# A change to a kernel

A Trainium2 kernel in Tile. Each change is traced through the code before it is run; then its result is given, and at the end why.

## The inputs

From the reference program:

~~~python
D_MODEL = 1024
BATCH = 1
SEQ = 256
DEPTH = 2
CHUNK = 64
N_MIXERS = 2
MIX_WIDTH = D_MODEL // 2
SGU_CHUNK = 128
SGU_HEADS = 4
SGU_HEAD_DIM = MIX_WIDTH // SGU_HEADS
CONV_WIDTH = 3
N_MEM = 256
XA_HEADS = 4
XA_HEAD_DIM = MIX_WIDTH // XA_HEADS
N_EXPERTS = 16
N_GROUPS = 4
GROUP_SIZE = N_EXPERTS // N_GROUPS
TOP_K = 2
D_EXPERT = D_MODEL // 2
N_A = (DEPTH + 1) // 2
N_B = DEPTH // 2
ALPHA = (2 * DEPTH) ** 0.25
BETA = (8 * DEPTH) ** -0.25
LN_EPS = 1e-5
H_A = 8
NOPE = 64
ROPE_D = 32
V_A = 64
Q_LORA = 256
KV_LORA = 128
W_A = H_A * V_A
H_B = 8
HD_B = 64
W_B = H_B * HD_B
H_C = 8
HD_C = 64
W_C = H_C * HD_C
DECAY_LORA = 64
AAA_LORA = 64
MV_LORA = 32
SHIFT_COLS = 3 * W_C + DECAY_LORA + AAA_LORA
ROPE_THETA = 10000.0
Q_BLOCK = 128
RWKV_DECAY_SCALE = 0.606531
GN_EPS = 64e-5
EPS = 1e-6
NEG_INF = -1e30
IN_SIZES = (Q_LORA, KV_LORA, ROPE_D, W_A,
            W_B, W_B, W_B, H_B, W_B,
            SHIFT_COLS, W_C,
            3 * D_MODEL)
IN_COLS = sum(IN_SIZES)
def setup_inputs(seed=0):
    out = dict(first_inputs(seed))
    for name, value in second_inputs(seed + 1).items():
        if name != "x":
            out[name + "_2"] = value
    return out
def setup_inputs(seed=0):
    import zlib
    import numpy as np
    out = dict(_drawn_inputs(seed))
    spreads = {}
    factors = {'sgu_ln_g': 3.352,
     'sgu_b': 2.82,
     'mla_qa_g_2': 8.0,
     'mla_kva_g_2': 8.0,
     'mla_q_g_2': 8.0,
     'mla_knope_g_2': 8.0,
     'mla_krope_g_2': 8.0,
     'fox_q_g_2': 8.0,
     'fox_k_g_2': 8.0,
     'rwkv_k_k_2': 4.502,
     'rwkv_lnx_g_2': 6.327,
     'rwkv_lnx_b_2': 6.379}
    for name, (base, spread) in spreads.items():
        noise = np.random.default_rng([zlib.crc32(name.encode()), seed]).standard_normal(out[name].shape)
        drawn = base * np.exp(spread * noise) if base else spread * noise
        out[name] = __import__('jax').numpy.asarray(drawn.astype(out[name].dtype))
    for name, factor in factors.items():
        out[name] = (out[name] * factor).astype(out[name].dtype)
    return out
~~~

## The kernel

This version passes the check below. Parts that the changes do not touch are left out, as marked.

~~~python
from contextlib import ExitStack
import numpy as np
import concourse.bass as bass
import concourse.tile as tile
from concourse import mybir
F32 = mybir.dt.float32
F32R = mybir.dt.float32r
I32 = mybir.dt.int32
AF = mybir.ActivationFunctionType
ALU = mybir.AluOpType
AX = mybir.AxisListType
PSUM = bass.MemoryType.PSUM
P = 128
S = 256
TT = 2
D = 1024
KD = 8
NE = 16
# ... lines 19 to 29 stand in the diff
    cols = {}
    cols["ident"] = (p[:, None] == q[None, :])
    cols["ustrict"] = (p[:, None] < q[None, :])
    cols["uincl"] = (p[:, None] <= q[None, :])
    cols["ones"] = np.ones((P, P))
    same = (p[:, None] // 64) == (q[None, :] // 64)
# ... lines 36 to 38 left out
    cols["causal"] = np.where(q[None, :] <= p[:, None], 0.0, -1e30)
# ... lines 40 to 43 left out
    cols["m_st"] = a[:, None] < b[None, :]
    cols["m_in"] = a[:, None] <= b[None, :]
    cols["m_d"] = (b[None, :] < a[:, None]) & blk
    cols["m_dt"] = (a[:, None] < b[None, :]) & blk
    cols["m_off"] = (b[None, :] // 8) < (a[:, None] // 8)
    cols["i64"] = a[:, None] == b[None, :]
# ... lines 50 to 52 left out
    inv = np.float32(10000.0) ** (-np.arange(0, 32, 2, dtype=np.float32) / np.float32(32))
    ang = np.arange(S, dtype=np.float32)[:, None] * inv[None, :].astype(np.float32)
    cols["cos"] = np.cos(ang).reshape(TT, P, 16).transpose(1, 0, 2).reshape(P, 32)
    cols["sin"] = np.sin(ang).reshape(TT, P, 16).transpose(1, 0, 2).reshape(P, 32)
    at, parts, n = {}, [], 0
    for k, v in cols.items():
        v = np.asarray(v, np.float32)
        at[k] = (n, v.shape[1])
        n += v.shape[1]
        parts.append(v)
# ... lines 63 to 82 left out
def layout(inputs):
# ... lines 84 to 111 left out
    wu = _kp(x["w_up"]).reshape(2, NE, P, 2, WSLOT).transpose(0, 1, 3, 2, 4)
# ... lines 113 to 137 left out
def run(gen):
    for _ in gen:
        pass
def lane(net, gen, arena, offset=0):
    while True:
        before, net.sl = net.sl, arena
        with net.tc.high_priority(offset=offset):
            end = next(gen, run) is run
        net.sl = before
        if end:
            return
        yield
def drive(main, *others):
    due = [0.0] * len(others)
    for _ in main:
        for i, (g, n) in enumerate(others):
            due[i] += n
            while due[i] >= 1:
# ... lines 156 to 165 stand in the diff
def chain(*gens):
    for g in gens:
        yield from g
class Slots:
    def __init__(self, groups):
        self.free = [(pool, f"{pre}{i}", size) for pool, pre, n, size in groups for i in range(n)]
        self.held = {}
        self.held_t = {}
    def give(self, pre, arenas):
        for pool, tag, size in [s for s in self.free if s[1].startswith(pre)]:
            arenas.pop(0).add(pool.tile([P, size // 4], F32, tag=tag, name=f"arena_{tag}"))
        self.free = [s for s in self.free if not s[1].startswith(pre)]
    def get(self, shape, dtype=F32, name="s"):
        n = int(np.prod(shape[1:])) * 4
        fit = [(s[2], i) for i, s in enumerate(self.free) if n <= s[2]]
        if not fit:
            raise RuntimeError(f"no slot for {name} {shape}: {[t.name for t in self.held_t.values()]}")
        s = self.free.pop(min(fit)[1])
        t = s[0].tile(shape, dtype, tag=s[1], name=f"{name}_{s[1]}")
        self.held[id(t)] = s
        self.held_t[id(t)] = t
        return t
    def put(self, *ts):
        for t in ts:
            del self.held_t[id(t)]
            self.free.append(self.held.pop(id(t)))
class Arena:
    owner = {}
    def __init__(self):
        self.segs, self.free, self.held, self.clock = [], [], {}, 0
        self.used = self.peak = 0
    def add(self, ap):
        self.segs.append(ap)
        self.free.append((len(self.segs) - 1, 0, ap.shape[1], 0))
    def get(self, shape, dtype=None, name=""):
        n = -(-int(np.prod(shape[1:])) // 16) * 16
        fit = [f for f in self.free if f[2] >= n]
        if not fit:
            raise RuntimeError(f"no room for {name} {shape}: {[h[1] for h in self.held.values()]}, "
                               f"free {sorted(f[2] for f in self.free)}")
        big = n >= 1024
        f = min(fit, key=lambda f: (f[2] != n, f[3] if f[2] == n else 0, f[2], f[1]))
        self.free.remove(f)
        seg, at, size, t = f
        if size > n:
            self.free.append((seg, at + n if big else at, size - n, t))
            at += 0 if big else size - n
        ap = self.segs[seg][:shape[0], at:at + int(np.prod(shape[1:]))]
        if len(shape) > 2:
            names = "abcdef"[:len(shape) - 1]
            ap = ap.rearrange(f"p ({' '.join(names)}) -> p {' '.join(names)}", **dict(zip(names, shape[1:])))
        self.held[id(ap)] = (ap, name, seg, at, n)
        self.owner[id(ap)] = self
        self.used += n
        self.peak = max(self.peak, self.used)
        return ap
    def room(self):
        return sum(f[2] for f in self.free if f[2] >= 1024)
    def put(self, *aps):
        for ap in aps:
            own = self.owner.pop(id(ap))
            if own is not self:
                own.owner[id(ap)] = own
                own.put(ap)
                continue
            _, _, seg, at, n = self.held.pop(id(ap))
            self.used -= n
            self.clock += 1
            t = self.clock
            for f in [f for f in self.free if f[0] == seg and (f[1] + f[2] == at or at + n == f[1])]:
# ... lines 236 to 241 stand in the diff
        self.next = 0
        self.live = {}
        self.heirs = []
        self.seen = []
    def load(self, key):
        ap = self.aps[key]
        t = self.slots.get([P, ap.shape[1]], F32, name="w")
        self.nc.sync.dma_start(out=t, in_=ap)
        self.live[key] = t
    def pump(self):
        while self.order and self.next < len(self.order) and self.slots.free:
            self.load(self.order[self.next])
            self.next += 1
    def get(self, key):
        self.pump()
        if not self.order and key not in self.live:
            self.load(key)
        self.seen.append(key)
        return self.live[key]
    def done(self, key):
        self.slots.put(self.live.pop(key))
# ... lines 263 to 265 left out
class Net:
    def __init__(self, ctx, tc, I, out, order=None, stop=None, dump=None):
        self.ctx, self.tc, self.nc, self.I, self.out = ctx, tc, tc.nc, I, out
        self.order, self.stop, self.dump = order, stop, dump or {}
        nc = self.nc
        self.cst = ctx.enter_context(tc.tile_pool(name="cst", bufs=1))
        self.wperm = ctx.enter_context(tc.tile_pool(name="wperm", bufs=1))
        self.hl = ctx.enter_context(tc.tile_pool(name="hl", bufs=2))
        self.c = self.cst.tile([P, CONSTS.shape[1]], F32, name="consts")
        self.pc = self.cst.tile([P, I["pcols"].shape[1]], F32, name="pcols")
        self.xres = self.cst.tile([P, TT, D], F32, name="xres")
    def C(self, name):
        a, n = CONST_AT[name]
        return self.c[:, a:a + n]
    def psum(self, tag="g", shape=(P, 512)):
        return self.ps.tile(list(shape), F32, tag=tag, name=f"ps_{tag}", bufs=self.banks[tag])
    def small(self, shape, name, dtype=F32):
        return self.sm.tile(shape, dtype, tag=name, name=name)
# ... lines 284 to 294 left out
        for _ in range(3):
# ... lines 296 to 301 left out
        self.nc.vector.tensor_tensor(lo, src, hi.bitcast(F32), op=ALU.subtract)
    def gemm(self, xh, xl, w, kt, n, ps, k0=0, first=True, last=True):
        nc = self.nc
        step = max(1, 1024 // n)
        for ka in range(0, kt, step):
            kn = min(step, kt - ka)
# ... lines 308 to 337 left out
    def split_feat(self, src, blocks, hi, lo, k0=0, gcol=None, tag="a"):
# ... lines 339 to 351 left out
        ps = self.psum(tag)
        self.nc.tensor.matmul(ps, self.C("ident")[:n, r:r + 1].to_broadcast([n, P]), tile_, start=True, stop=True)
        return ps
    def layer_norm(self, xs, n, g, b, outs, name):
        v = self.nc.vector
        nb = n // 512
        mv = self.small([P, TT, 2], name + "_mv")
# ... lines 359 to 366 left out
        for tt in range(TT):
            for h in range(nb):
                hs = slice(h * 512, h * 512 + 512)
# ... lines 370 to 374 left out
        nc, I, tc = self.nc, self.I, self.tc
# ... lines 376 to 428 left out
        nc, sl = self.nc, self.sl
        k_sb = sl.get([P, TT, 512], name="k_sb")
        for half, dst in ((0, k_sb), (1, self.vm)):
# ... lines 432 to 439 left out
    def attention(self, q, oh, ol):
        nc, sl = self.nc, self.sl
# ... lines 442 to 446 left out
        for hp in range(2):
            pT = sl.get([P, 2, TT, S], name="pT")
            for tt in range(TT):
# ... lines 450 to 453 left out
                mx = self.small([P, 2], "xa_mx")
# ... lines 455 to 478 left out
    def mixer(self, i, xh, xl):
        nc, sl = self.nc, self.sl
# ... lines 481 to 485 left out
        if i == 0:
            vv = sl.get([P, TT, 512], name="vv")
# ... lines 488 to 502 left out
            for tt in range(TT):
# ... lines 504 to 506 left out
                for h in range(4):
                    hs = slice(h * P, h * P + P)
# ... lines 509 to 514 left out
        else:
# ... lines 516 to 532 left out
            hp = sl.get([P, 4, S + 2], name="hp")
# ... lines 534 to 553 left out
    def out_norm(self, i, oh, ol):
        nc, sl = self.nc, self.sl
        x = self.xres
        for half in range(2):
            ps = [self.psum() for _ in range(TT)]
            run(self.gemm_stream(oh, ol, [("wout", i, half, j) for j in range(2)], ps))
            hs = slice(half * 512, half * 512 + 512)
# ... lines 561 to 585 left out
    def router(self, x1):
        nc, sl = self.nc, self.sl
# ... lines 588 to 633 left out
        rk = self.psum("a")
# ... lines 635 to 652 left out
    def overflow(self, i, x1, comb, slot, f):
        nc, tc, sl = self.nc, self.tc, self.sl
# ... lines 655 to 657 left out
        with tc.If(most > CAP):
# ... lines 659 to 667 left out
            with tc.For_i(0, NE, 1) as e:
# ... lines 669 to 702 left out
                for half in range(2):
                    hs = slice(half * 512, half * 512 + 512)
# ... lines 705 to 708 left out
    def moe(self, i, x1):
        nc, sl = self.nc, self.sl
# ... lines 711 to 716 left out
        for pr in range(NE // 2):
# ... lines 718 to 720 left out
            ea, eb = 2 * pr, 2 * pr + 1
# ... lines 722 to 784 left out
            for half in range(2):
                hs = slice(half * 512, half * 512 + 512)
# ... lines 787 to 794 left out
    def add_second(self, items, l):
        I = self.I
# ... lines 797 to 801 left out
        def proj(nm, h):
            n = {"wo2_": 2}.get(nm, 1)
            for j in range(n):
                items.append(((nm, l, h, j, "2"), I[f"{nm}{l}"][n * h + j]))
        win("r", "k", "v", "mix", "fq", "fk", "fv")
        items.append((("ws", l, "2"), I[f"win2s_{l}"]))
        win("gb")
        items.append((("uq", l, "2"), I[f"wuq_{l}"]))
        items.append((("ukv", l, "2"), I[f"wukv_{l}"]))
        win("ga", "gc")
        for x, (a, b) in zip("bac", ((2, 3), (0, 1), (4, 5))):
            for h, m in enumerate((a, b)):
# ... lines 814 to 817 left out
    def second_block(self):
        tc = self.tc
        with ExitStack() as ctx:
# ... lines 821 to 825 left out
            self.arenas = [Arena() for _ in range(4)]
            for a, n, name in zip(self.arenas, ARENAS, "rad", strict=False):
                a.add(b2.tile([P, n], F32, name=f"arena_{name}"))
            self.sl = self.arenas[0]
            self.sr = Arena()
            self.sr.add(b2.tile([P, 2048], F32R, name="arena_fr"))
            self.stream.heirs = [self.arenas[i] for i in HEIRS]
# ... lines 833 to 836 left out
                if self.stop == f"y_{l}":
                    return
    def bc_row(self, l, name):
        t = self.sl.get([P, 512], name=name)
# ... lines 841 to 846 stand in the diff
        self.busy = True
    def win_chunk(self, l, nm, evac):
        yield from self.turn()
        ps = [self.psum() for _ in range(TT)]
        yield from self.gemm_stream(self.hh, self.hlo, [("w", l, nm, j, "2") for j in range(2)], ps)
# ... lines 852 to 855 left out
    def layer2(self, l):
        nc, sl = self.nc, self.sl
# ... lines 858 to 860 left out
        self.sl = self.arenas[1]
        self.misc = self.bc_row(l, "misc")
        self.sl = sl
        hn = sl.get([P, TT, D], name="hn")
# ... lines 865 to 867 left out
        v.tensor_scalar(ss, ss, 1.0 / D, 1e-6, op0=ALU.mult, op1=ALU.add)
# ... lines 869 to 871 left out
        self.hh = self.b2.tile([P, KD, S], F32R, tag="hh", name="hh")
        self.hlo = self.b2.tile([P, KD, S], F32R, tag="hlo", name="hlo")
        self.split_feat(hn, KD, self.hh, self.hlo, gcol=16 + 11 * l)
        sl.put(hn)
# ... lines 876 to 887 stand in the diff
        sl.put(self.merged)
        for half in range(2):
            ps = [self.psum() for _ in range(TT)]
            run(self.gemm_stream(mh, ml, [("wo2_", l, half, j, "2") for j in range(2)], ps))
            hs = slice(half * 512, half * 512 + 512)
            for tt in range(TT):
                v.scalar_tensor_tensor(x[:, tt, hs], ps[tt], 0.5, x[:, tt, hs], op0=ALU.mult, op1=ALU.add)
    def dense(self, l):
        for br, gm in (("b", 2), ("c", 4), ("a", 0)):
# ... lines 897 to 903 stand in the diff
                sg.append(t)
            while br not in self.o:
                yield
            yield from self.project(l, br, self.o[br], g, sg)
    def project(self, l, br, o, g, sg):
        nc, sl = self.nc, self.sl
# ... lines 910 to 916 stand in the diff
        self.dumpit(f"o{br}_{l}", o)
        sl.put(g)
        while self.sr.held:
            yield
# ... lines 921 to 924 left out
        for half in range(2):
            t = sg[half]
            yield from self.turn()
            ps = [self.psum() for _ in range(TT)]
            yield from self.gemm_stream(oh, ol, [("wp" + br, l, half, 0, "2")], ps)
            hs = slice(half * 512, half * 512 + 512)
            for tt in range(TT):
                if first:
                    v.scalar_tensor_tensor(mg[:, tt, hs], t[:, tt], 1.0, ps[tt], op0=ALU.add, op1=ALU.mult)
                else:
                    v.scalar_tensor_tensor(t[:, tt], t[:, tt], 1.0, ps[tt], op0=ALU.add, op1=ALU.mult)
                    nc.gpsimd.tensor_tensor(mg[:, tt, hs], mg[:, tt, hs], t[:, tt], op=ALU.add)
            self.busy = False
            sl.put(t)
# ... lines 939 to 945 stand in the diff
        yield from self.win_chunk(l, nm, evac)
        return g
    def copy_chunk(self, l, nm):
        t = self.sl.get([P, TT, 512], name=nm)
        yield from self.win_chunk(l, nm, lambda tt, ps: self.nc.scalar.copy(t[:, tt], ps))
        return t
    def head_rsqrt(self, x, n, heads, name, mean=True):
        v = self.nc.vector
        ss = self.small([P, TT, heads], name + "_ss")
        for tt in range(TT):
            sq = self.sl.get([P, heads, n], name=name + "_sq")
            self.nc.gpsimd.tensor_tensor(sq, x[:, tt], x[:, tt], op=ALU.mult)
            v.tensor_reduce(ss[:, tt], sq, axis=AX.X, op=ALU.add)
# ... lines 959 to 965 left out
    def causal(self, q, k, vv, rows, scale, o):
        nc, sl = self.nc, self.sl
        v = nc.vector
        msk = self.C("causal")
        for hb in (0, 4):
            qT, kT = sl.get([rows, 4, S], name="qT"), sl.get([rows, 4, S], name="kT")
            for src, dst in ((q, qT), (k, kT)):
                self.to_feat(src[:, :, hb * rows:(hb + 4) * rows], 4,
                             lambda b0, nb, ps: nc.scalar.copy(dst[:, b0:b0 + nb], ps), rows=rows, tag="b")
                yield
            for tt in range(TT):
                nk = (tt + 1) * P
                hg = 512 // nk
                for h0 in range(0, 4, hg):
# ... lines 980 to 985 left out
                    mx = self.small([P, hg], f"at_mx{hg}")
# ... lines 987 to 1016 left out
    def fox_in(self, l):
        nc, sl = self.nc, self.sl
        v = nc.vector
        aug = self.aug = {}
        for nm in ("fq", "fk"):
# ... lines 1022 to 1037 left out
        ps = [self.psum() for _ in range(TT)]
# ... lines 1039 to 1047 left out
        ab = self.small([P, TT, 8], "ff_ab")
        v.scalar_tensor_tensor(ab, f, -1.0, f, op0=ALU.mult, op1=ALU.max)
        u = self.small([P, TT, 8], "ff_u")
        nc.scalar.activation(u, ab, AF.Exp, scale=-1.0)
# ... lines 1052 to 1055 left out
        v.tensor_tensor(ab, w2, w2, op=ALU.mult)
        v.tensor_scalar(u, ab, 1.0 / 17, None, op0=ALU.mult)
        for n in (15, 13, 11, 9, 7, 5, 3):
            v.scalar_tensor_tensor(u, u, 1.0 / n, ab, op0=ALU.add, op1=ALU.mult)
# ... lines 1060 to 1063 left out
        nc.tensor.matmul(cum[:, 0], self.C("uincl"), f[:, 0], start=True, stop=True)
        nc.tensor.matmul(cum[:, 1], self.C("ones"), f[:, 0], start=True, stop=False)
        nc.tensor.matmul(cum[:, 1], self.C("uincl"), f[:, 1], start=False, stop=True)
# ... lines 1067 to 1070 left out
    def fox(self, l):
        sl, aug, fv = self.sl, self.aug, self.fv
        o = sl.get([P, TT, 512], name="ob")
        yield from self.causal(*(aug[nm].rearrange("p t h d -> p t (h d)") for nm in ("fq", "fk")),
                               fv.rearrange("p t (h d) -> p t h d", h=8), 66, 1.0, o)
        sl.put(fv, aug["fq"], aug["fk"])
        self.o["b"] = o
    def rope(self, x, heads, name):
        v = self.nc.vector
        sh = [P, TT, heads, 16]
        cos = self.C("cos").rearrange("p (t d) -> p t d", t=TT)[:, :, None].to_broadcast(sh)
        sin = self.C("sin").rearrange("p (t d) -> p t d", t=TT)[:, :, None].to_broadcast(sh)
        a, b = x[:, :, :, :16], x[:, :, :, 16:]
        t = [self.sl.get(sh, name=f"{name}{i}") for i in range(4)]
        v.tensor_tensor(t[0], a, cos, op=ALU.mult)
        v.tensor_tensor(t[1], b, sin, op=ALU.mult)
        v.tensor_tensor(t[2], b, cos, op=ALU.mult)
        v.tensor_tensor(t[3], a, sin, op=ALU.mult)
# ... lines 1089 to 1095 stand in the diff
        ss = self.small([P, TT, 2], "c_ss")
        sq = sl.get([P, 256], name="c_sq")
        for tt in range(TT):
            nc.scalar.activation(sq, cx[:, tt, :256], AF.Square, accum_out=ss[:, tt, 0:1], scale=1.0 / 16)
            nc.scalar.activation(sq[:, :128], cx[:, tt, 256:], AF.Square, accum_out=ss[:, tt, 1:2],
# ... lines 1101 to 1108 left out
        while self.sr.held:
# ... lines 1110 to 1114 left out
        q = sl.get([P, TT, 8, 96], name="mq")
        qf = q.rearrange("p t h d -> p t (h d)")
        yield from self.turn()
        key = ("uq", l, "2")
        w = self.stream.get(key).rearrange("p (k n) -> p k n", n=768)
        for a, n in ((0, 512), (512, 256)):
            ps = [self.psum() for _ in range(TT)]
            yield from self.gemm(ch, cl, w[:, :, a:a + n], 2, n, ps)
# ... lines 1123 to 1129 stand in the diff
            ps = [self.psum() for _ in range(TT)]
            yield from self.gemm(ch, cl, w[:, :, a:a + 512], 1, 512, ps, k0=2)
            for tt in range(TT):
                p4 = ps[tt].rearrange("p (h d) -> p h d", h=4)
                h0 = a // 128
                nc.scalar.copy(kn[:, tt, h0:h0 + 4], p4[:, :, :64])
                v.tensor_copy(vv[:, tt, h0:h0 + 4], p4[:, :, 64:])
        self.stream.done(key)
        self.busy = False
        self.sr.put(ch, cl)
        r = self.head_rsqrt(q, 96, 8, "mq")
        v.tensor_tensor(q, q, r[:, :, :, None].to_broadcast([P, TT, 8, 96]), op=ALU.mult)
        nc.gpsimd.tensor_tensor(q, q, self.mcol("q_g")[:, None, None, :].to_broadcast([P, TT, 8, 96]), op=ALU.mult)
# ... lines 1143 to 1153 stand in the diff
        v.tensor_tensor(kr, kr, self.mcol("kr_g")[:, None, None, :].to_broadcast([P, TT, 1, 32]), op=ALU.mult)
# ... lines 1155 to 1162 stand in the diff
    def shift_mix(self, p, prev, mu, n, eng):
        nc = self.nc
        nc.vector.memset(prev[0:1, 0], 0.0)
        nc.gpsimd.dma_start(out=prev[1:P], in_=p[0:P - 1])
        nc.gpsimd.dma_start(out=prev[0:1, 1], in_=p[P - 1:P, 0])
        eng.tensor_tensor(prev, prev, p, op=ALU.subtract)
        eng.tensor_tensor(prev, prev, mu[:, None, :].to_broadcast([P, TT, n]), op=ALU.mult)
        eng.tensor_tensor(p, p, prev, op=ALU.add)
    def rwkv_in(self, l):
        nc, sl = self.nc, self.sl
        self.rk = {}
        for nm in ("r", "k", "v"):
            mu = self.bc_row(l, f"mu_{nm}")
            t = yield from self.copy_chunk(l, nm)
            prev = sl.get([P, TT, 512], name="prev")
            self.shift_mix(t, prev, mu, 512, nc.gpsimd if nm == "r" else nc.vector)
            sl.put(prev, mu)
            self.rk[nm] = t
        mx = sl.get([P, TT, 128], name="mx")
        self.cx = self.arenas[1].get([P, TT, 384], name="cx")
        def evac(tt, ps):
            nc.scalar.copy(mx[:, tt], ps[:, :128])
            nc.scalar.copy(self.cx[:, tt], ps[:, 128:])
        yield from self.win_chunk(l, "mix", evac)
        prev = sl.get([P, TT, 128], name="prev")
# ... lines 1188 to 1201 stand in the diff
    def rwkv_prep(self, l):
        nc, sl, rk = self.nc, self.sl, self.rk
        v, g = nc.vector, nc.gpsimd
        r, k, vv, mx = rk["r"], rk["k"], rk["v"], rk["mx"]
# ... lines 1206 to 1208 left out
        def row(name):
            t = self.bc_row(l, name)
            return t, t[:, None, :].to_broadcast(sh)
# ... lines 1212 to 1215 left out
        nc.scalar.activation(mx[:, :, :64], mx[:, :, :64], AF.Tanh)
        mxT = sl.get([P, 1, S], name="mxT")
        self.to_feat(mx, 1, lambda b0, nb, ps: nc.scalar.copy(mxT, ps))
        sl.put(mx)
        yield
        zw, a = big("zw"), big("aa")
        for t, base, nm in ((zw, 0, "w0"), (a, 64, "a0")):
            w0, _ = row(nm)
# ... lines 1224 to 1236 left out
        dp, dm, di, de = big("dp"), big("dm"), big("di"), big("de")
# ... lines 1238 to 1253 left out
        pcs = self.small([P, TT, 4, 2], "pcs")
# ... lines 1255 to 1265 left out
        km = big("km")
        v.scalar_tensor_tensor(km, a, -1.0, tb, op0=ALU.add, op1=ALU.mult)
        sl.put(t)
        v.scalar_tensor_tensor(km, km, 1.0, k, op0=ALU.add, op1=ALU.mult)
# ... lines 1270 to 1273 left out
        al = dm
# ... lines 1275 to 1278 left out
        g.tensor_tensor(bt, r, km, op=ALU.mult)
        g.tensor_tensor(bt, bt, tb, op=ALU.mult)
        sl.put(t)
        bonus = self.small([P, TT, 8], "bonus")
        v.tensor_reduce(bonus, h4(bt), axis=AX.X, op=ALU.add)
# ... lines 1284 to 1287 left out
        v.tensor_tensor(di, km, di, op=ALU.mult)
        ks = di
        yield
        fa = self.arenas[3]
        arF = fa.get([P, 4, 2, S], name="arF")
        bF, kF = fa.get([P, 4, S], name="bF"), fa.get([P, 4, S], name="kF")
        self.to_feat(al, 4, lambda b0, nb, ps: nc.scalar.copy(arF[:, b0:b0 + nb, 0], ps))
        yield
        self.to_feat(bs, 4, lambda b0, nb, ps: v.tensor_copy(bF[:, b0:b0 + nb], ps))
        yield
        self.to_feat(r, 4, lambda b0, nb, ps: nc.scalar.copy(arF[:, b0:b0 + nb, 1], ps))
        yield
# ... lines 1300 to 1328 stand in the diff
            gT, H, y0 = res[i]
            if q:
                ys = [self.psum("a")[:, :256].rearrange("p (j n) -> p j n", j=4) for _ in range(2)]
                cs = slice(64 * c, 64 * c + 64)
                for j in range(4):
                    for par in range(2):
                        hs = slice(64 * par, 64 * par + 64)
                        nc.tensor.matmul(ys[par][cs, j], arF[hs, j, 1, i * P + 64 * c:i * P + 64 * c + 64], st[hs, j], start=True, stop=True)
                yv = y0.rearrange("p (j r) n -> p r j n", r=2)
            if q < 3:
                if q:
                    sp = self.psum("a")[:, :256].rearrange("p (j n) -> p j n", j=4)
                    for j in range(4):
                        for par in range(2):
                            hs = slice(64 * par, 64 * par + 64)
                            nc.tensor.matmul(sp[hs, j], gT[hs, j, c], st[hs, j], start=True, stop=True)
                    new = self.small([P, 4, 64], "st")
                    v.tensor_tensor(new, sp, H[:, :, c], op=ALU.add)
                    st = new
                else:
                    st = H[:, :, 0]
            if q:
                for par in range(2):
                    v.tensor_tensor(yv[cs, par], yv[cs, par], ys[par][cs], op=ALU.add)
            yield
        sl.put(arF, res[0][0], res[0][1], res[1][0], res[1][1])
        y = sl.get([P, TT, 512], name="y")
        for tt in range(TT):
            g.tensor_copy(h4(y)[:, tt], res[tt][2])
            sl.put(res[tt][2])
        y4 = h4(y)
        mu = self.small([P, TT, 8], "gn_mu")
        v.tensor_reduce(mu, y4, axis=AX.X, op=ALU.add)
# ... lines 1362 to 1385 left out
    def value_mix(self, vv):
        nc, sl, I = self.nc, self.sl, self.I
# ... lines 1388 to 1393 left out
        self.to_feat(vv, 4, lambda b0, nb, ps: nc.scalar.copy(vT[:, b0:b0 + nb], ps))
        ps = self.psum("a")[:32, :S]
# ... lines 1396 to 1398 left out
        dT = sl.get([32, S], name="dT")
        nc.scalar.copy(dT, ps)
# ... lines 1401 to 1403 left out
        for tt in range(TT):
            ps = self.psum("a")
            nc.tensor.matmul(ps, dT[:, tt * P:tt * P + P], vu, start=True, stop=True)
            v.tensor_tensor(nu[:, tt], ps, v0, op=ALU.add)
        sl.put(dT, vu, v0)
        nc.scalar.activation(nu, nu, AF.Tanh, scale=0.5)
        df = self.vfirst
        v.tensor_tensor(df, df, vv, op=ALU.subtract)
        v.scalar_tensor_tensor(nu, nu, 1.0, df, op0=ALU.add, op1=ALU.mult)
# ... lines 1413 to 1456 stand in the diff
                nc.scalar.copy(o, ps)
# ... lines 1458 to 1550 stand in the diff
        def add(name, ap, keys):
            for j, key in enumerate(keys):
                items.append((key, ap[j]))
        def add_in(i, order):
            w = I["winb" if i else "wina"]
            for c in order:
                for j in range(2):
                    items.append((("win", i, c, j), w[2 * c + j]))
        def add2(nm, i, key=None):
            w = I[f"{nm}{i}"]
            for c in range(2):
                for j in range(2):
                    items.append(((nm, i, c, j), w[2 * c + j]))
        def add_moe(i, pairs):
            for pr in pairs:
                for s in range(6):
                    for e in (2 * pr, 2 * pr + 1):
                        items.append((("moe", i, e, s), I["moe"][i, e, s]))
# ... lines 1569 to 1593 left out
def plan(shapes):
    nc = new_core()
    I = {k: nc.dram_tensor(f"in_{k}_dram", s, F32, kind="ExternalInput").ap() for k, s in shapes.items()}
# ... lines 1597 to 1601 left out
def net(tc, I, out, stop=None, dump=None):
# ... lines 1603 to 1605 left out
def kernel(**inputs):
# ... lines 1607 to 1610 left out
    I = {k[3:-5]: nc.dram_tensor(k, a.shape, mybir.dt.from_np(a.dtype), kind="ExternalInput").ap()
# ... lines 1612 to 1618 left out
~~~

## The check

Each version is built for the chip and then run in the instruction-level simulator with its race detector on. The run must end, and the outputs must be finite and agree with the reference within bounds. A version can fail by a data race, a semaphore race, a deadlock, NaN or inf, wrong values, a read of memory that it has not written, or a refusal by the build. The simulator fills memory that was never written with NaN and refuses most reads of bytes that still belong to an earlier tile. Tile gives a tile its slot at its first write; tiles of one tag take their slots in the order in which the code first writes them, while other ready work may be reordered; a deadlock over slots is found when the kernel is built. The race detector takes semaphore waits and drains, with what follows from them, as order. Queue order serves between TensorE's matmuls and transposes, except in the row-tile case below; on another engine it does not order a compute instruction's write after an earlier compute instruction's read, whatever the distance. It also counts as data races, when nothing orders them, two engines on one PSUM bank and 32-partition quadrant, reads included; two matmuls from different row tiles of one tiling mode into one bank and quadrant; and two Pool instructions in which different Q7 cores both read or both write the same 16 partitions, the cores being counted from each operand's start partition. A wait on an engine's compute instruction covers its earlier compute instructions. Most reads of SBUF or PSUM bytes last written under another tensor's name are refused, padding included.

## Change 1, to the kernel above

~~~diff
--- before.py
+++ after.py
@@ -19,11 +19,12 @@
 CAP = 64
 ALPHA = 4.0 ** 0.25
 WSLOT = 2048
-ARENAS = 9216, 5376, 5120
+ARENAS = 13056, 5120, 1600
 HEIRS = 3, 3, 0, 1, 1
-R1, R2, R3, R4 = 5, 1.5, 1.5, 2
-PRIO_A = 100
-PRIO_R = 300
+R1, R2, R3, R4, R5 = 3, 1, 0.3, 1, 2
+PRIO_A = 0
+PRIO_R = 100
+PRIO_S = 100
 def _consts():
     p = np.arange(P)
     q = np.arange(P)
@@ -156,10 +157,12 @@
                 due[i] -= 1
                 next(g, None)
 def weave(*gens):
-    live = list(gens)
+    live = [[g, n, 0.0] for g, n in gens]
     while live:
         for item in list(live):
-            for _ in range(item[1]):
+            item[2] += item[1]
+            while item[2] >= 1:
+                item[2] -= 1
                 if next(item[0], run) is run:
                     live.remove(item)
                     break
@@ -236,6 +239,19 @@
                 self.free.remove(f)
                 at, n = min(at, f[1]), n + f[2]
             self.free.append((seg, at, n, t))
+class Either:
+    def __init__(self, *arenas):
+        self.arenas, self.open = arenas, False
+    def get(self, shape, dtype=None, name=""):
+        n = -(-int(np.prod(shape[1:])) // 16) * 16
+        for a in self.arenas[:None if self.open else 1]:
+            if any(f[2] >= n for f in a.free):
+                return a.get(shape, dtype, name)
+        raise RuntimeError(f"no room for {name} {shape}, open {self.open}: {[h[1] for a in self.arenas for h in a.held.values()]}")
+    def fits(self, n):
+        return any(f[2] >= n for a in self.arenas[:None if self.open else 1] for f in a.free)
+    def put(self, *aps):
+        self.arenas[0].put(*aps)
 class Stream:
     def __init__(self, nc, slots, aps, order):
         self.nc, self.slots, self.aps, self.order = nc, slots, aps, order
@@ -841,6 +857,10 @@
         r = ROWS2.index(name)
         self.nc.gpsimd.dma_start(out=t, in_=self.I[f"rows2_{l}"][r:r + 1, :].to_broadcast([P, 512]))
         return t
+    def claim(self, shape, name):
+        while not self.sl.fits(int(np.prod(shape[1:]))):
+            yield
+        return self.sl.get(shape, name=name)
     def turn(self):
         while self.busy:
             yield
@@ -876,12 +896,17 @@
         self.merged = None
         self.o = {}
         R, A, Dn, _ = self.arenas
-        att = lane(self, chain(self.fox_in(l), self.fox(l), self.mla(l)), A, PRIO_A)
-        dense = lane(self, self.dense(l), Dn)
+        ea, ed = Either(A, R), Either(Dn, R, A)
+        gates = self.gates = {}
+        ins = lane(self, chain(self.fox_in(l), self.mla_in(l)), ea, PRIO_A)
+        att = lane(self, chain(self.fox(l), self.mla(l)), ea, PRIO_A)
+        dense = lane(self, self.dense(l), ed)
         run(lane(self, self.rwkv_in(l), R))
-        drive(lane(self, self.rwkv_prep(l), R, PRIO_R), (att, R1))
-        drive(lane(self, self.rwkv(l), R, PRIO_R), (att, R2), (dense, R3))
-        weave((att, 1), (dense, R4))
+        drive(lane(self, self.rwkv_prep(l), R, PRIO_R), (ins, R1))
+        drive(lane(self, self.solves(l), R, PRIO_S), (ins, R2), (dense, R3))
+        run(ins)
+        ea.open = ed.open = True
+        weave((lane(self, self.rwkv_out(l), R, PRIO_R), 1), (att, R4), (dense, R5))
         sl.put(self.misc)
         mh, ml = (self.b2.tile([P, KD, S], F32R, tag=t, name=t) for t in ("hh", "hlo"))
         self.split_feat(self.merged, KD, mh, ml)
@@ -897,7 +922,7 @@
             g = yield from self.gate(l, "g" + br)
             sg = []
             for half in range(2):
-                t = self.sl.get([P, TT, 512], name="sg")
+                t = yield from self.claim([P, TT, 512], "sg")
                 def evac(tt, ps, t=t):
                     self.nc.scalar.activation(t[:, tt], ps, AF.Tanh, scale=0.5)
                 yield from self.win_chunk(l, f"m{gm + half}", evac)
@@ -910,7 +935,7 @@
         v = nc.vector
         first = self.merged is None
         if first:
-            self.merged = sl.get([P, TT, D], name="merged")
+            self.merged = yield from self.claim([P, TT, D], "merged")
         mg = self.merged
         for tt in range(TT):
             v.scalar_tensor_tensor(o[:, tt], o[:, tt], 0.5, g[:, tt], op0=ALU.mult, op1=ALU.mult)
@@ -939,7 +964,7 @@
             yield
         self.sr.put(oh, ol)
     def gate(self, l, nm):
-        g = self.sl.get([P, TT, 512], name=nm)
+        g = yield from self.claim([P, TT, 512], nm)
         def evac(tt, ps):
             self.nc.scalar.activation(g[:, tt], ps, AF.Tanh, scale=0.5)
             self.nc.vector.scalar_tensor_tensor(g[:, tt], g[:, tt], 1.0, ps, op0=ALU.add, op1=ALU.mult)
@@ -1089,7 +1114,7 @@
         v.tensor_tensor(a, t[0], t[1], op=ALU.subtract)
         v.tensor_tensor(b, t[2], t[3], op=ALU.add)
         self.sl.put(*t)
-    def mla(self, l):
+    def mla_in(self, l):
         nc, sl = self.nc, self.sl
         v = nc.vector
         cx = self.cx
@@ -1123,7 +1148,8 @@
             for tt in range(TT):
                 nc.scalar.copy(qf[:, tt, a:a + n], ps[tt][:, :n])
         self.stream.done(key)
-        kn, vv = sl.get([P, TT, 8, 64], name="mkn"), sl.get([P, TT, 8, 64], name="mv")
+        k, vv = sl.get([P, TT, 8, 96], name="mk"), sl.get([P, TT, 8, 64], name="mv")
+        kn = k[:, :, :, :64]
         key = ("ukv", l, "2")
         w = self.stream.get(key).rearrange("p (k n) -> p k n", k=1)
         for a in (0, 512):
@@ -1143,11 +1169,9 @@
         self.rope(q[:, :, :, 64:], 8, "rp")
         yield
         r = self.head_rsqrt(kn, 64, 8, "mk")
-        k = sl.get([P, TT, 8, 96], name="mk")
-        v.tensor_tensor(k[:, :, :, :64], kn, r[:, :, :, None].to_broadcast([P, TT, 8, 64]), op=ALU.mult)
-        nc.gpsimd.tensor_tensor(k[:, :, :, :64], k[:, :, :, :64],
+        v.tensor_tensor(kn, kn, r[:, :, :, None].to_broadcast([P, TT, 8, 64]), op=ALU.mult)
+        nc.gpsimd.tensor_tensor(kn, kn,
                                 self.mcol("kn_g")[:, None, None, :].to_broadcast([P, TT, 8, 64]), op=ALU.mult)
-        sl.put(kn)
         kr = self.kr[:, :, None, :]
         r = self.head_rsqrt(kr, 32, 1, "mr")
         v.tensor_tensor(kr, kr, r[:, :, :, None].to_broadcast([P, TT, 1, 32]), op=ALU.mult)
@@ -1155,8 +1179,12 @@
         self.rope(kr, 1, "rk")
         nc.gpsimd.tensor_copy(k[:, :, :, 64:], kr.to_broadcast([P, TT, 8, 32]))
         yield
+        self.mq = q, k, vv
+    def mla(self, l):
+        sl = self.sl
+        q, k, vv = self.mq
         o = sl.get([P, TT, 512], name="oa")
-        yield from self.causal(qf, k.rearrange("p t h d -> p t (h d)"), vv, 96,
+        yield from self.causal(q.rearrange("p t h d -> p t (h d)"), k.rearrange("p t h d -> p t (h d)"), vv, 96,
                                float(96 ** -0.5), o)
         sl.put(vv, q, k)
         self.o["a"] = o
@@ -1188,14 +1216,12 @@
         self.shift_mix(mx, prev, self.mcol("mu_x"), 128, nc.vector)
         sl.put(prev)
         self.rk["mx"] = mx
-    def packed(self, lhsT, rhs, lhsT2=None, rhs2=None):
-        ps = self.psum("a").rearrange("p (h n) -> p h n", h=8)
+    def packed(self, lhsT, rhs, tag):
+        ps = self.psum(tag).rearrange("p (h n) -> p h n", h=8)
         for h in range(8):
             for c in range(2):
                 cs = slice(64 * c, 64 * c + 64)
-                self.nc.tensor.matmul(ps[cs, h], lhsT[cs, h], rhs[cs, h], start=True, stop=lhsT2 is None)
-                if lhsT2 is not None:
-                    self.nc.tensor.matmul(ps[cs, h], lhsT2[cs, h], rhs2[cs, h], start=False, stop=True)
+                self.nc.tensor.matmul(ps[cs, h], lhsT[cs, h], rhs[cs, h], start=True, stop=True)
         return ps
     def pk(self, name):
         return self.sl.get([P, 8, 64], name=name)
@@ -1300,29 +1326,41 @@
         self.to_feat(ks, 4, lambda b0, nb, ps: v.tensor_copy(kF[:, b0:b0 + nb], ps))
         sl.put(r, bs, ks)
         yield
-        g.tensor_tensor(b, b, de, op=ALU.mult)
-        g.tensor_tensor(km, km, de, op=ALU.mult)
-        sl.put(de)
-        be, ke = b, km
+        rbk = sl.get([P, TT, 2, 2, 512], name="rbk")
+        lo, hi = slice(0, 64), slice(64, P)
+        v.tensor_tensor(rbk[lo, :, 1, 0], b[lo], de[lo], op=ALU.mult)
+        v.tensor_tensor(rbk[hi, :, 1, 1], km[hi], de[hi], op=ALU.mult)
+        g.tensor_tensor(b[hi], b[hi], de[hi], op=ALU.mult)
+        g.tensor_tensor(b[lo], km[lo], de[lo], op=ALU.mult)
+        nc.gpsimd.dma_start(out=rbk[lo, :, 1, 1], in_=b[hi])
+        nc.gpsimd.dma_start(out=rbk[hi, :, 1, 0], in_=b[lo])
+        sl.put(de, b, km)
         if l == 0:
             g.tensor_copy(self.vfirst, vv)
         else:
             yield from self.value_mix(vv)
-        self.rk = arF, bF, kF, al, be, ke, vv, pcs, bonus
-    def rwkv(self, l):
+        self.rk = arF, bF, kF, al, rbk, vv, pcs, bonus
+    def solves(self, l):
+        sl = self.sl
+        arF, bF, kF, al, rbk, vv, pcs, bonus = self.rk
+        res = self.res = [None, None]
+        live = [(i, self.solve(i, arF, bF, kF, al, rbk, vv, pcs, "ab"[i], res)) for i in range(TT)]
+        while live:
+            for item in list(live):
+                if next(item[1], run) is run:
+                    live.remove(item)
+                yield
+        sl.put(bF, kF, al, rbk)
+    def rwkv_out(self, l):
         nc, sl = self.nc, self.sl
         v, g = nc.vector, nc.gpsimd
-        arF, bF, kF, al, be, ke, vv, pcs, bonus = self.rk
+        arF, bF, kF, al, rbk, vv, pcs, bonus = self.rk
+        res = self.res
         def h4(t):
             return t.rearrange("p t (h d) -> p t h d", h=8)
         def row(name):
             t = self.bc_row(l, name)
             return t, t[:, None, :].to_broadcast([P, TT, 512])
-        res = []
-        for i in range(TT):
-            x = yield from self.solve(i, arF, bF, kF, al, be, ke, vv, pcs)
-            res.append(x)
-        sl.put(bF, kF, al, be, ke)
         st = None
         for q in range(4):
             i, c = divmod(q, 2)
@@ -1413,44 +1451,61 @@
         v.scalar_tensor_tensor(vv, nu, 0.5, vv, op0=ALU.mult, op1=ALU.add)
         sl.put(nu)
         yield
-    def solve(self, i, arF, bF, kF, al, be, ke, vv, pcs):
+    def solve(self, i, arF, bF, kF, al, rbk, vv, pcs, tag, res):
         nc, sl = self.nc, self.sl
         v, g = nc.vector, nc.gpsimd
         def mk(name, n=4):
             return self.C(name)[:, None, :].to_broadcast([P, n, 64])
-        def hv(t, i_=None):
-            t = t if i_ is None else t[:, i_]
-            return t.rearrange("p (h n) -> p h n", h=8)
+        def hv(t):
+            return t[:, i].rearrange("p (h n) -> p h n", h=8)
         def par_view(t):
             return t.rearrange("p (j r) n -> p r j n", r=2)
         def tok(c):
             return slice(i * P + 64 * c, i * P + 64 * c + 64)
-        dT, rbT, akT, rkT, d = (self.pk(n) for n in ("dT", "rbT", "akT", "rkT", "d"))
+        def half(par):
+            return slice(64 * par, 64 * par + 64)
+        V = hv(vv)
+        uv = sl.get([P, 2, 8, 64], name="uv")
+        for c in range(2):
+            nc.gpsimd.dma_start(out=uv[64:, c], in_=V[half(c)])
         X = sl.get([P, 3, 8, 64], name="X")
-        g.tensor_copy(X[:, 1], hv(al, i))
+        g.tensor_copy(X[:, 1], hv(al))
         off = X[:, 0]
-        def prod(lF, rhs, n, outs):
-            ps = [self.psum("a")[:, :4 * n * 64].rearrange("p (j a n) -> p j a n", j=4, a=n) for _ in range(2)]
-            for par in range(2):
-                hs = slice(64 * par, 64 * par + 64)
-                for j in range(4):
+        dT, akT, d = (self.pk(n) for n in ("dT", "akT", "d"))
+        for par in range(2):
+            hs = half(par)
+            ps = self.psum(tag).rearrange("p (j a n) -> p j a n", j=4, a=2)
+            for j in range(4):
+                for a, lF in enumerate((bF, kF)):
                     for c in range(2):
-                        nc.tensor.matmul(ps[par][64 * c:64 * c + 64, j], lF[hs, j, tok(c)],
-                                         rhs[hs, j, :, tok(c)], start=True, stop=True)
-            for par in range(2):
-                for o, a, m in outs:
-                    v.tensor_tensor(par_view(o)[:, par], ps[par][:, :, a], mk(m), op=ALU.mult)
-        bF4 = bF[:, :, None, :]
-        prod(arF[:, :, 0], bF4, 1, ((d, 0, "m_d"), (off, 0, "m_off")))
-        yield
-        prod(bF, arF, 2, ((dT, 0, "m_dt"), (rbT, 1, "m_in")))
-        yield
-        prod(kF, arF, 2, ((akT, 0, "m_st"), (rkT, 1, "m_in")))
-        yield
-        V = hv(vv, i)
-        def mm(name, a, b, add=None, eng="act"):
-            ps = self.packed(a, b)
-            o = self.pk(name)
+                        nc.tensor.matmul(ps[half(c), j, a], lF[hs, j, tok(c)], arF[hs, j, 0, tok(c)],
+                                         start=True, stop=True)
+            v.tensor_tensor(par_view(dT)[:, par], ps[:, :, 0], mk("m_dt"), op=ALU.mult)
+            v.tensor_tensor(par_view(akT)[:, par], ps[:, :, 1], mk("m_st"), op=ALU.mult)
+        yield
+        ps = self.psum(tag).rearrange("p (r j n) -> p r j n", r=2, j=4)
+        for par in range(2):
+            hs = half(par)
+            for j in range(4):
+                for c in range(2):
+                    nc.tensor.matmul(ps[half(c), par, j], arF[hs, j, 0, tok(c)], bF[hs, j, tok(c)], start=True, stop=True)
+        for o, m in ((d, "m_d"), (off, "m_off")):
+            mb = self.C(m)[:, None, None, :].to_broadcast([P, 2, 4, 64])
+            v.tensor_tensor(par_view(o), ps, mb, op=ALU.mult)
+        yield
+        RB = rbk[:, i, 0].rearrange("p c (j r n) -> p r j c n", j=4, r=2)
+        for par in range(2):
+            hs = half(par)
+            ps = self.psum(tag).rearrange("p (j c n) -> p j c n", j=4, c=2)
+            for j in range(4):
+                for c in range(2):
+                    for a, lF in enumerate((bF, kF)):
+                        nc.tensor.matmul(ps[half(a), j, c], lF[hs, j, tok(c)], arF[hs, j, 1, tok(c)], start=True, stop=True)
+            mb = self.C("m_in")[:, None, None, :].to_broadcast([P, 4, 2, 64])
+            v.tensor_tensor(RB[:, par], ps, mb, op=ALU.mult)
+        yield
+        def mm(o, a, b, add=None, eng="act"):
+            ps = self.packed(a, b, tag)
             if add is not None:
                 v.tensor_tensor(o, ps, add, op=ALU.add)
             elif eng == "act":
@@ -1458,93 +1513,86 @@
             else:
                 v.tensor_copy(o, ps)
             return o
-        d2 = mm("d2", dT, d)
+        d2 = mm(self.pk("d2"), dT, d)
+        sl.put(d)
         z = self.pk("z")
         g.tensor_tensor(z, dT, mk("i64", 8), op=ALU.add)
-        ps = self.packed(akT, V)
-        nc.scalar.copy(X[:, 2], ps)
-        sl.put(akT, d, dT)
-        yield
-        z2 = mm("z2", d2, z, add=z)
+        sl.put(dT)
+        mm(X[:, 2], akT, V, eng="dve")
+        sl.put(akT)
+        yield
+        mm(z, d2, z, add=z)
+        yield
+        t = mm(self.pk("t"), d2, z)
+        yield
+        mm(z, d2, t, add=z)
+        sl.put(d2, t)
+        yield
+        mT = mm(self.pk("mT"), off, z)
+        for h0 in range(0, 8, 2):
+            ps = self.psum(tag)[:, :384].rearrange("p (h a n) -> p h a n", h=2, a=3)
+            for h in range(2):
+                for c in range(2):
+                    nc.tensor.matmul(ps[half(c), h], z[half(c), h0 + h], X[half(c), :, h0 + h], start=True, stop=True)
+            o = X[:, :, h0:h0 + 2].rearrange("p a h n -> p h a n")
+            if h0 % 4:
+                v.tensor_copy(o, ps)
+            else:
+                nc.scalar.copy(o, ps)
         sl.put(z)
         yield
-        t = mm("t", d2, z2)
-        yield
-        z3 = mm("z3", d2, t, add=z2)
-        sl.put(z2, d2, t)
-        yield
-        mx = sl.get([P, 3, 8, 64], name="mx")
-        def wide(o, lhsT, rhs, n, hp):
-            o, rhs = (t.rearrange("p a h n -> p h a n") for t in (o, rhs))
-            for h0 in range(0, 8, hp):
-                ps = self.psum("a")[:, :hp * n * 64].rearrange("p (h a n) -> p h a n", h=hp, a=n)
-                for h in range(hp):
-                    for c in range(2):
-                        cs = slice(64 * c, 64 * c + 64)
-                        nc.tensor.matmul(ps[cs, h], lhsT[cs, h0 + h], rhs[cs, h0 + h], start=True, stop=True)
-                if (h0 // hp) % 2:
-                    v.tensor_copy(o[:, h0:h0 + hp], ps)
-                else:
-                    nc.scalar.copy(o[:, h0:h0 + hp], ps)
-        mT = mm("mT", off, z3)
-        wide(mx, z3, X, 3, 2)
-        sl.put(z3, X)
-        yield
-        m2 = mm("m2", mT, mx[:, 0])
-        q1 = self.pk("q1")
-        g.tensor_tensor(q1, mT, mk("i64", 8), op=ALU.add)
-        sl.put(mT)
-        yield
-        q2 = mm("q2", m2, q1, add=q1)
-        sl.put(q1)
-        yield
-        t = mm("t", m2, q2)
-        yield
-        q3 = mm("q3", m2, t, add=q2)
-        sl.put(q2, m2, t)
-        yield
-        wu = sl.get([P, 2, 8, 64], name="wu")
-        wide(wu, q3, mx[:, 1:3], 2, 4)
-        sl.put(q3, mx)
-        W, U = wu[:, 0], wu[:, 1]
-        yield
-        Be, Ke = hv(be, i), hv(ke, i)
+        m2 = mm(self.pk("m2"), mT, X[:, 0])
+        g.tensor_tensor(mT, mT, mk("i64", 8), op=ALU.add)
+        q = mT
+        yield
+        mm(q, m2, q, add=q)
+        yield
+        t = mm(self.pk("t"), m2, q)
+        yield
+        mm(q, m2, t, add=q)
+        sl.put(m2, t)
+        yield
+        W = sl.get([64, 2, 8, 64], name="W")
+        for c in range(2):
+            for h0 in (0, 4):
+                ps = self.psum(tag)[:64].rearrange("p (h a n) -> p h a n", h=4, a=2)
+                for h in range(4):
+                    nc.tensor.matmul(ps[:, h], q[half(c), h0 + h], X[half(c), 1:3, h0 + h], start=True, stop=True)
+                nc.scalar.copy(W[:, c, h0:h0 + 4], ps[:, :, 0])
+                v.tensor_copy(uv[:64, c, h0:h0 + 4], ps[:, :, 1])
+        sl.put(q, X)
+        yield
         nch = 2 if i == 0 else 1
         gT, H, y0 = sl.get([P, 4, nch, 64], name="gT"), sl.get([P, 4, nch, 64], name="H"), self.pk("y0")
         dI = sl.get([P, 4, 2, 64], name="dI")
         g.tensor_tensor(dI, self.C("i64")[:, None, None, :].to_broadcast([P, 4, 2, 64]),
                         pcs[:, i, :, :, None].to_broadcast([P, 4, 2, 64]), op=ALU.mult)
-        ps = [self.psum("a").rearrange("p (j a n) -> p j a n", j=4, a=2) for _ in range(2)]
+        M = rbk[:, i].rearrange("p a c (h n) -> p a c h n", h=8)
         for c in range(2):
-            cs = slice(64 * c, 64 * c + 64)
-            for h in range(8):
-                j, par = divmod(h, 2)
-                hs = slice(64 * par, 64 * par + 64)
-                nc.tensor.matmul(ps[c][hs, j, 0], W[cs, h], rbT[cs, h], start=True, stop=True)
-                if c < nch:
-                    nc.tensor.matmul(ps[c][hs, j, 1], W[cs, h], Be[cs, h], start=True, stop=True)
-        for c in range(2):
-            v.tensor_tensor(arF[:, :, 1, tok(c)], ps[c][:, :, 0], arF[:, :, 1, tok(c)], op=ALU.add)
+            ps = self.psum(tag).rearrange("p (j a n) -> p j a n", j=4, a=2)
+            for j in range(4):
+                for par in range(2):
+                    nc.tensor.matmul(ps[half(par), j], W[:, c, 2 * j + par], M[:64, :, c, 2 * j + par], start=True, stop=True)
+            v.tensor_tensor(arF[:, :, 1, tok(c)], ps[:, :, 0], arF[:, :, 1, tok(c)], op=ALU.add)
             if c < nch:
-                v.tensor_tensor(gT[:, :, c], ps[c][:, :, 1], dI[:, :, c], op=ALU.add)
-        sl.put(dI)
-        yield
-        ps = [self.psum("a")[:, :256].rearrange("p (j n) -> p j n", j=4) for _ in range(nch)]
+                v.tensor_tensor(gT[:, :, c], ps[:, :, 1], dI[:, :, c], op=ALU.add)
+        sl.put(dI, W)
+        yield
+        ps = self.psum(tag)[:, :256 * nch].rearrange("p (j c n) -> p j c n", j=4, c=nch)
         for c in range(nch):
-            cs = slice(64 * c, 64 * c + 64)
-            for h in range(8):
-                j, par = divmod(h, 2)
-                hs = slice(64 * par, 64 * par + 64)
-                nc.tensor.matmul(ps[c][hs, j], Be[cs, h], U[cs, h], start=True, stop=False)
-                nc.tensor.matmul(ps[c][hs, j], Ke[cs, h], V[cs, h], start=False, stop=True)
-        for c in range(nch):
-            nc.scalar.copy(H[:, :, c], ps[c])
-        yield
-        ps = self.packed(rbT, U, rkT, V)
+            for j in range(4):
+                for par in range(2):
+                    h = 2 * j + par
+                    nc.tensor.matmul(ps[half(par), j, c], M[:, 1, c, h], uv[:, c, h], start=True, stop=True)
+        nc.scalar.copy(H, ps)
+        ps = self.psum(tag).rearrange("p (h n) -> p h n", h=8)
+        for h in range(8):
+            for c in range(2):
+                nc.tensor.matmul(ps[half(c), h], M[:, 0, c, h], uv[:, c, h], start=True, stop=True)
         nc.scalar.copy(y0, ps)
-        sl.put(rbT, rkT, wu)
-        yield
-        return gT, H, y0
+        sl.put(uv)
+        res[i] = gT, H, y0
+        yield
     def build(self):
         I = self.I
         items = []
~~~

### Trace

1. The hunks, in the diff's order.
- Constants: `ARENAS` becomes 13056, 5120, 1600; new rates `R1` to `R5` and priorities.
- `weave`: accepts fractional rates; no buffers.
- `Either`, `claim`: allocation over several arenas, yielding until there is room.
- `layer2`: lanes `ins`, `att`, `dense`, `solves`, `rwkv_out`.
- `dense`, `project`, `gate`: `sg`, `merged`, `g` come from `claim`.
- `mla` is split into `mla_in` and `mla`; `kn` is a view of `k` [P, 2, 8, 96].
- `packed`: takes a PSUM `tag`, one matmul per (h, c).
- `rwkv_prep`: new `rbk` [P, 2, 2, 2, 512], filled by two DVE writes and two SBUF-to-SBUF DMAs.
- `solves`, `rwkv_out`: two solves interleaved on PSUM tags "a" and "b".
- `solve`: new `uv`, merged PSUM tiles for `d`/`off` and `H`, rewritten products for `dT`/`akT`, `RB`, `W`, `gT`, `y0`; in-place updates of `z`, `q`, `X`.

2. Space. The old arenas hold 9216 + 5376 + 5120 = 19712 words, the new 13056 + 5120 + 1600 = 19776. Growth is 64 words, 256 bytes per partition. The other pools are left out, so no total can be formed. `Dn` holds 1600 words: `g` takes 1024, and the first `sg` (1024) does not fit in the remaining 576. `claim` yields until `ed.open` is set after `run(ins)`, so `dense` idles through the `solves` drive and raises nothing. Whether `R` holds `rbk` (4096 words) and both solves depends on segments handed over in lines left out.

3. Can `ins` spin for ever in `run(ins)`? `dense` calls `turn()` inside `win_chunk` for gate "gb". At rate 0.3 it could hold `busy` when the drive ends. The number of yields in `gemm_stream` is left out, so this is not decidable from the printed lines. Each solve has about 14 yields, so the drive makes about 30 steps and `dense` gets about 9.

4. `kn = k[:, :, :, :64]`. It is written by `nc.scalar.copy(kn[:, tt, h0:h0 + 4], p4[:, :, :64])` for a = 0 and 512, so h0 = 0 and 4 and all 8 heads are covered. Columns 64:96 are written by `nc.gpsimd.tensor_copy(k[:, :, :, 64:], ...)` before `self.mq` is set. `sl.put(kn)` is removed, which matches `kn` no longer being an allocation. `k` is whole when `causal` reads it.

5. `rbk[..., 1, c]` must hold Be on partitions 0:64 and Ke on 64:128 for chunk c.
- c = 0: lo receives `b[lo]*de[lo]`; hi receives the DMA of `b[lo]`, which Pool overwrote with `km[lo]*de[lo]`.
- c = 1: lo receives the DMA of `b[hi]` = `b[hi]*de[hi]`; hi receives `km[hi]*de[hi]`.

The DVE read of `b[lo]` is traced before the Pool overwrite, and Tile draws that edge. Inputs and outputs of each Pool instruction start on the same partition. Both halves of both chunks are written, with the intended factors.

6. First PSUM tile of `solve`. A new `self.psum(tag)` is taken inside `for par in range(2)`. For par = 0 the operands `lF[hs, ...]` and `arF[hs, ...]` start at partition 0; for par = 1 at partition 64. Each row tile gets its own tile, and the two DVE reads stand between the uses. Columns: j·128 + a·64, 512 in all, one bank. The row tiles stay apart here.

7. Second PSUM tile: `ps = self.psum(tag).rearrange("p (r j n) -> p r j n", r=2, j=4)` stands outside the `par` loop. It is [128, 512] fp32, 2 KiB per partition, one bank. The matmul is `nc.tensor.matmul(ps[half(c), par, j], arF[hs, j, 0, tok(c)], bF[hs, j, tok(c)], ...)`, K = 64, M = 64, N = 64. By the Trainium skill, "TensorE: Matmul & The Clock Gate", the row position follows the start partition of `lhsT`/`rhs`, the column position that of the output. Trips for i = 0:
- par 0, j 0, c 0: row tile 0, output partitions 0:64, columns 0:64.
- par 0, j 3, c 1: row tile 0, partitions 64:128, columns 192:256.
- par 1, j 0, c 0: row tile 64, partitions 0:64, columns 256:320.
- par 1, j 3, c 1: row tile 64, partitions 64:128, columns 448:512.

Do two row tiles write one bank and quadrant? Par 0, c 0 and par 1, c 0 both write quadrants 0 and 1 of this bank, from row tiles 0 and 64 of the same 64×64 mode. What orders them? All 16 matmuls are consecutive on TensorE, with no yield, no reader and no drain in between; the columns are disjoint, and between two TensorE instructions Tile gives queue order only, no wait. The inputs of par 1 were written by copies that do not depend on the par 0 matmuls. Only queue order is left, and the check does not accept it across row tiles. The Trainium skill, "PSUM — Partial Sum Buffer", says different row tiles cannot use one bank at the same time, software must synchronise them, and disjoint columns of a bank and quadrant still collide. The removed `prod` kept them apart with `[self.psum("a")... for _ in range(2)]` and `ps[par]`. This is a PSUM bank conflict on every schedule.

8. `RB` block: a tile per `par` again; outputs `ps[half(a), j, c]` come from one row tile. The DVE write fills `rbk[:, i, 0]` for both c and both parities, rb on lo and rk on hi, matching `uv`.

9. `packed` and the `X` loop: for c = 0 the operands and output sit on 0:64, for c = 1 on 64:128. Two row tiles share the bank but write quadrants 0–1 and 2–3, which are disjoint. In-place `mm(z, d2, z, add=z)` reads `z` on TensorE, then DVE writes it after reading that PSUM tile; the order holds. The `X` loop overwrites heads h0, h0 + 1 only after their matmuls, and `mT` reads `off` earlier in trace order.

10. `W` block: a tile per (c, h0), one row tile each. `nc.scalar.copy` and `v.tensor_copy` read the same bank; Tile serialises two engines on one bank within a tensor. `uv[64:]` comes from the DMAs of V, `uv[:64]` from these copies, so `uv` is complete.

11. `gT`: `W[:, c, h]` and `M[:64, ...]` all start at partition 0, N = 128, and both `a` slices were written. `H` and `y0` use K = 128 with `uv`; one row position, sums Be·U + Ke·V and rb·U + rk·V as before.

12. Weighing. Steps 4 to 6 and 8 to 11 close. Steps 2 and 3 rest on lines left out and show no failure in the printed code. Step 7 is certain: the `d`/`off` product puts row tiles 0 and 64 into one bank and the same quadrants with queue order alone, first in layer 0, solve 0. The forecast is a failure by a data race reported at those matmuls.

Verdict before the run: it fails with a data race (chance of passing: 6 in 100).

### Result

The version failed with a data race.

~~~text
PsumBankConflict: PSUM bank conflict (core 0): PE WRITE(ps_a_5592) and the earlier PE WRITE(ps_a_5592) both use PSUM bank 0, partitions 0-31, and nothing orders them: the earlier instruction is PE instruction #2532 and engine PE is only synchronized with PE instructions through #2508. PSUM collision: two Tensor Engine matmuls from different row tiles (stationary operands at SBUF partitions 0 and 64, tiling mode 64x64) write the same PSUM bank quadrant (partitions 0-63 and 0-63) without ordering. The PE array runs different row tiles of one tiling mode concurrently; on trn2 this is NRT error 1004 (PSUM_COLLISION) at 4 or more fp32 columns per matmul and silently wrong sums at 1-2 columns.
Prior Instruction I-5599 :  PE Matmult out=[dt.float32@ps_a_5592_set+192:[[512, 64], [1, 64]]] in=[dt.float32@arena_x4_4573_set+768:[[2048, 64], [1, 64]], dt.float32@arena_x3_4540_set+1536:[[2048, 64], [1, 64]]] start_tensor_calc=True stop_tensor_calc=True tile_size=(64, 64) tile_position=(0, 0) 
Current Instruction I-5601 :  PE Matmult out=[dt.float32@ps_a_5592_set+256:[[512, 64], [1, 64]]] in=[dt.float32@arena_x4_4573_set+131072:[[2048, 64], [1, 64]], dt.float32@arena_x3_4540_set+131072:[[2048, 64], [1, 64]]] start_tensor_calc=True stop_tensor_calc=True tile_size=(64, 64) tile_position=(64, 0) 
~~~

## Trying a fix

Step 7 found this fault. In the second PSUM tile of `solve`, I-5599 writes columns 192:256 of `ps_a_5592` from row tile 0 and I-5601 columns 256:320 from row tile 64, unordered. One tile per `par` separates them, as the neighbouring products already do.

~~~diff
--- before.py
+++ after.py
@@ -1484,13 +1484,12 @@
             v.tensor_tensor(par_view(akT)[:, par], ps[:, :, 1], mk("m_st"), op=ALU.mult)
         yield
-        ps = self.psum(tag).rearrange("p (r j n) -> p r j n", r=2, j=4)
         for par in range(2):
             hs = half(par)
+            ps = self.psum(tag)[:, :256].rearrange("p (j n) -> p j n", j=4)
             for j in range(4):
                 for c in range(2):
-                    nc.tensor.matmul(ps[half(c), par, j], arF[hs, j, 0, tok(c)], bF[hs, j, tok(c)], start=True, stop=True)
-        for o, m in ((d, "m_d"), (off, "m_off")):
-            mb = self.C(m)[:, None, None, :].to_broadcast([P, 2, 4, 64])
-            v.tensor_tensor(par_view(o), ps, mb, op=ALU.mult)
+                    nc.tensor.matmul(ps[half(c), j], arF[hs, j, 0, tok(c)], bF[hs, j, tok(c)], start=True, stop=True)
+            for o, m in ((d, "m_d"), (off, "m_off")):
+                v.tensor_tensor(par_view(o)[:, par], ps, mk(m), op=ALU.mult)
         yield
         RB = rbk[:, i, 0].rearrange("p c (j r n) -> p r j c n", j=4, r=2)
~~~

Each tile now takes matmuls from one row tile, and both mask products read it before the next `par` takes a tile, so even one slot per tag cannot deadlock. Eight matmuls fill the 256 columns read. One more PSUM tile per solve adds no space. The main risk is a hidden second fault, such as Pool instructions on `b[hi]`, whose cores are counted from partition 64, beside whole-width ones; that leaves a pass likely but not sure. Chance of passing: 77 in 100.

The patched version passed the check.

The run confirms that the cause was whole: the patched version passed the check, though it was not run on a chip. The patch cures the fault, since no PSUM tile of this product now takes two row tiles. It gives up the merged tile and the joint mask write, so two DVE products become four. The Pool risk named in the forecast was not reported. No other printed place shows the same slip.

## Why change 1 failed

The deciding rule is in the message and in the Trainium skill, "PSUM — Partial Sum Buffer", which agree: different row tiles of one tiling mode must not write one bank and quadrant unsynchronised. The original `prod` was protected by `ps[par]`, one tile per parity.

A chip would be harmed: each matmul writes 64 fp32 columns, above the 4-column threshold for error 1004 (not run).

The trace in hindsight. Step 7 decided it, with the right tile, row tiles and quadrants. Step 3's "about 14 yields" is 15 by count, so the drive makes 32 steps; 9 for `dense` stands. Step 2's "idles through the `solves` drive" is too strong: `g` fits in `Dn`, so `dense` first runs gate "gb" in its steps, as step 3 says, and can lack room only at the first `sg`. Step 1 has two DVE writes and two DMAs fill `rbk`; they fill only `rbk[:, :, 1]`, and `solve` fills `rbk[:, :, 0]` through `RB`, as step 8 says. Steps 2 and 3 rested on left-out lines. The patched version keeps those arenas, rates and `run(ins)` and passed, so space and the `busy` spin are settled for the build. Step 12's solve 0 fits `ps_a` and token offset 0; the message does not name the layer. The trace named no second fault, and the run showed none.

To carry over. When a change merges PSUM tiles into one bank, list for each matmul the operands' start partition and the output's quadrants. Two row tiles of one tiling mode that write the same quadrant of one bank with only queue order between them conflict even at disjoint columns.
